# A change to a kernel

A Trainium2 kernel in raw Bass. Each change is traced through the code before it is run; then its result is given, and at the end why.

## The inputs

From the reference program:

~~~python
D_MODEL = 1024
BATCH = 1
SEQ = 256
DEPTH = 2
CHUNK = 64
N_A_LAYERS = max(1, DEPTH // 2)
N_B_LAYERS = DEPTH - N_A_LAYERS
N_HEADS = 16
HEAD_DIM = D_MODEL // N_HEADS
Q_BLOCK = 128
CONV_K = 31
N_EXPERTS = 16
N_GROUPS = 4
EXPERTS_PER_GROUP = N_EXPERTS // N_GROUPS
TOP_K = 2
D_EXPERT = D_MODEL
MOE_BLOCK = 256
ALPHA = (2.0 * DEPTH) ** 0.25
BETA = (8.0 * DEPTH) ** -0.25
LN_EPS = 1e-5
kernel_name = "yoco_conformer_fox_grouped_moe_deepnorm"
_drawn_inputs = setup_inputs
def setup_inputs(seed: int = 0) -> dict:
    key = jax.random.key(seed)
    ks = jax.random.split(key, 32)
    D, H, F, E = D_MODEL, N_HEADS, D_EXPERT, N_EXPERTS
    f32 = jnp.float32
    def nrm(i, shape, scale):
        return jax.random.normal(ks[i], shape, f32) * scale
    w_kvf = jnp.concatenate([
        nrm(20, (D, D), D ** -0.5),
        nrm(21, (D, D), BETA * D ** -0.5),
        nrm(22, (D, H), 0.1 * D ** -0.5)], axis=1)
    return {
        "x": nrm(0, (BATCH, SEQ, D), 1.0),
        "c": nrm(1, (BATCH, D), 1.0),
        "w_ada": nrm(2, (DEPTH, D, 6 * D), 0.1 * D ** -0.5),
        "b_ada": nrm(3, (DEPTH, 6 * D), 0.01),
        "ln_mix_g": 1.0 + nrm(4, (DEPTH, D), 0.02),
        "ln_mix_b": nrm(5, (DEPTH, D), 0.02),
        "ln_ffn_g": 1.0 + nrm(6, (DEPTH, D), 0.02),
        "ln_ffn_b": nrm(7, (DEPTH, D), 0.02),
        "w_pw1": nrm(8, (N_A_LAYERS, D, 2 * D), D ** -0.5),
        "b_pw1": nrm(9, (N_A_LAYERS, 2 * D), 0.01),
        "w_dw": nrm(10, (N_A_LAYERS, CONV_K, 1, D), CONV_K ** -0.5),
        "b_dw": nrm(11, (N_A_LAYERS, D), 0.01),
        "conv_ln_g": 1.0 + nrm(12, (N_A_LAYERS, D), 0.02),
        "conv_ln_b": nrm(13, (N_A_LAYERS, D), 0.02),
        "w_pw2": nrm(14, (N_A_LAYERS, D, D), BETA * D ** -0.5),
        "b_pw2": nrm(15, (N_A_LAYERS, D), 0.01),
        "w_ada_kv": nrm(16, (D, 2 * D), 0.1 * D ** -0.5),
        "b_ada_kv": nrm(17, (2 * D,), 0.01),
        "w_kvf": w_kvf,
        "b_f": 1.0 + 4.0 * jax.random.uniform(ks[23], (H,), f32),
        "w_q": nrm(24, (N_B_LAYERS, D, D), D ** -0.5),
        "w_o": nrm(25, (N_B_LAYERS, D, D), BETA * D ** -0.5),
        "router_w": nrm(26, (D, E), D ** -0.5),
        "router_b": nrm(27, (E,), 0.01),
        "w_gate": nrm(28, (DEPTH, E, D, F), D ** -0.5),
        "w_up": nrm(29, (DEPTH, E, D, F), D ** -0.5),
        "w_down": nrm(30, (DEPTH, E, F, D), BETA * F ** -0.5),
    }
def setup_inputs(seed=0):
    import zlib
    import numpy as np
    out = dict(_drawn_inputs(seed))
    spreads = {}
    factors = {'b_pw1': 3.617, 'conv_ln_g': 3.615, 'b_ada_kv': 4.046}
    for name, (base, spread) in spreads.items():
        noise = np.random.default_rng([zlib.crc32(name.encode()), seed]).standard_normal(out[name].shape)
        drawn = base * np.exp(spread * noise) if base else spread * noise
        out[name] = __import__('jax').numpy.asarray(drawn.astype(out[name].dtype))
    for name, factor in factors.items():
        out[name] = (out[name] * factor).astype(out[name].dtype)
    return out
~~~

## The kernel

This version passes the check below. Parts that the changes do not touch are left out, as marked.

~~~python
import collections
import math
from contextlib import ExitStack
import concourse.bass as bass
from concourse import mybir
F32 = mybir.dt.float32
I32 = mybir.dt.int32
ALU = mybir.AluOpType
ACT = mybir.ActivationFunctionType
AX = mybir.AxisListType
P = 128
BANK = 512
SLOTS = 32
STRIPS = 4
# ... lines 15 to 17 left out
def trunk_kernel(nc, x, c, w_ada, b_ada, ln_mix_g, ln_mix_b, ln_ffn_g, ln_ffn_b,
# ... lines 19 to 21 left out
    DEPTH, E, D, F = w_gate.shape
# ... lines 23 to 25 left out
    HD = D // HEADS
    GROUPS, PER = 4, 4
    TT = SEQ // P
    KD = D // P
    KH = KD // 2
# ... lines 31 to 34 left out
    QUART = D // STRIPS
    NC = QUART // P
# ... lines 37 to 81 left out
    def user(index):
        if index in BY_VECTOR:
            return "vector"
        return "expert" if any(first <= index < first + 6 * E for first in (L_MOE0, L_MOE1)) else "half"
# ... lines 86 to 95 left out
    pw1_cols = w_pw1[0].rearrange("(h p k) (v j f) -> j h p (k v) f", h=2, k=KH, v=2, f=PW1_F)
# ... lines 97 to 105 left out
    with ctx:
        def sb(name, shape, dt=F32):
            return ctx.enter_context(nc.sbuf_tensor(name, shape, dt))
        def sem(name):
            return ctx.enter_context(nc.semaphore(name))
        def slot(index):
            return ring[:, home[index], :] if home[index] < RING else spare
        ring = sb("ring", [P, RING, KH * D])
        xs = sb("xs", [P, TT, D])
        hs = sb("hs", [P, TT, D])
        work = sb("work", [P, 7168 + KD * SEQ])
# ... lines 117 to 124 left out
        ident = sb("ident", [P, P])
        before = sb("before", [P, P])
# ... lines 127 to 160 left out
        at = [0]
        def part(n, **kw):
            a = work[:, at[0]:at[0] + n]
            at[0] += n
            return a.rearrange(kw["to"], **{k: v for k, v in kw.items() if k != "to"}) if kw else a
        Xg = part(QUART)
        XT = part(QUART, to="p (c s) -> p c s", c=NC)
        hh = part(QUART)
        MOST = SEQ // SLOTS
        hhT_all = part(MOST * QUART)
        hhT = part(QUART, to="p (c s) -> p c s", c=NC)
        yb = part(QUART)
# ... lines 173 to 180 left out
        XM = work[:, at[0]:at[0] + QUART]
        r_ge = part(2 * GROUPS * PER * PER, to="p (r i j) -> p r i j", i=PER, j=PER)
        r_gt = part(2 * GROUPS * PER * PER, to="p (r i j) -> p r i j", i=PER, j=PER)
        g2b = part(QUART)
        assert at[0] <= 7168 + KD * SEQ - EXTRA * KH * D
        spare = work[:, 7168 + KD * SEQ - KH * D:7168 + KD * SEQ]
        parts = work[:, 0:2 * SEQ].rearrange("p (b t) -> p b t", b=2)
        at[0] = 0
# ... lines 189 to 195 left out
        at[0] = 0
# ... lines 197 to 202 left out
        at[0] = 7168 - SEQ
# ... lines 204 to 209 left out
        acc = QT.rearrange("p k t -> p (k t)")
        rT = xs[:, :, :].rearrange("p t d -> p (t d)").rearrange("p (k t) -> p k t", k=KD)
        at[0] = 3 * KD * SEQ
        ltok = part(TT * HEADS, to="p (t h) -> p t h", t=TT)
        rmax, nmax, rsum, rinv = (part(2 * HEADS, to="p (i s) -> p i s", i=PAIRS) for _ in range(4))
        PRT = [hflat[:, 4 * 3 * P:5 * 3 * P], part(3 * P)]
        assert at[0] <= 7168 - SEQ
        def diagonal(i, s):
            return (QT, KT)[s // 2][:, i, (s % 2) * P:(s % 2 + 1) * P]
        PS = ctx.enter_context(nc.psum_tensor("PS", [P, 8, BANK], F32))
        B_GATE, B_UP, B_Y, B_M = 4, 5, 6, 7
        gate_ps, up_ps, X_ps, XT_ps = (PS[:, b, 0:QUART] for b in (4, 5, 6, 7))
        hhT_ps, y_ps, GWT_ps = (PS[:, b, QUART:2 * QUART] for b in (4, 7, 6))
        def sums(t, s):
            at = QUART * (STRIPS * t + s) if STRIPS == 2 else BANK * s + QUART * t
            return PS[:, at // BANK, at % BANK:at % BANK + QUART]
        landed = [sem(f"landed{i}") for i in range(RING + EXTRA)]
        half_free = sem("half_free")
        expert_free = sem("expert_free")
        vector_free = sem("vector_free")
        consts = sem("consts")
        colrows_in = sem("colrows_in")
        c_in = sem("c_in")
        rows_zeroed = sem("rows_zeroed")
        rows_in = sem("rows_in")
        brow_in = sem("brow_in")
        acc_ready = sem("acc_ready")
        lncol_done = sem("lncol_done")
        lncol_in = sem("lncol_in")
        rT_ready = sem("rT_ready")
        router_in = sem("router_in")
        x_in = sem("x_in")
        x_done = sem("x_done")
        out_done = sem("out_done")
        dchain = sem("dchain")
        cols_turned = sem("cols_turned")
        cols_copied = sem("cols_copied")
        taps_spread = sem("taps_spread")
        taps_copied = sem("taps_copied")
        taps_zeroed = sem("taps_zeroed")
        stack_ready = sem("stack_ready")
        u_shifted = sem("u_shifted")
        shift_copied = sem("shift_copied")
        shift_used = sem("shift_used")
        c_acted = sem("c_acted")
        col_done = sem("col_done")
        col_copied = sem("col_copied")
        acol_part = sem("acol_part")
        acol_ready = sem("acol_ready")
        shift_ready = sem("shift_ready")
        n_half = sem("n_half")
        XT_begun = sem("XT_begun")
        x_kept = sem("x_kept")
        ada_done = sem("ada_done")
        ada_added = sem("ada_added")
        spread = sem("spread")
        spread_used = sem("spread_used")
        h_ready = sem("h_ready")
        h_turned = sem("h_turned")
        gain_kept = sem("gain_kept")
# ... lines 270 to 309 left out
        sil_ready = sem("sil_ready")
        hh_ready = sem("hh_ready")
# ... lines 312 to 365 left out
        def by_chunk(a):
            return a.rearrange("s (h p k) -> s h k p", h=2, k=KH)
        def sums_chunks(t, h):
            tile = PS[:, 2 * h:2 * h + 2, QUART * t:QUART * (t + 1)]
            return tile.rearrange("s b (p k) -> s b p k", k=KH)
        def hs_chunks(t, h):
            tile = hs[:, t, h * HALF:(h + 1) * HALF]
            return tile.rearrange("s (k b p) -> s b p k", b=2, k=KH)
        def chunks(tile, t):
            return tile[:, t, :].rearrange("s (h k p) -> s h k p", h=2, k=KH)
# ... lines 376 to 388 left out
        def _(sp):
            def load(index, source):
                if index in opens:
                    sp.wait_ge(logits_parted, 2 * opens[index] + 2)
                elif earlier[index] is not None:
                    freed = {"expert": expert_free, "half": half_free, "vector": vector_free}[user(earlier[index])]
# ... lines 395 to 434 left out
        def _(pool):
# ... lines 436 to 439 left out
            pool.memset(ident[:, :], 0.0).then_inc(consts, 1)
# ... lines 441 to 452 left out
            pool.affine_select(out=ident[:, :], in_=ident[:, :], compare_op=ALU.not_equal, fill=1.0, base=0,
# ... lines 454 to 468 left out
            pool.tensor_copy(row_or_one[:, :], ident[:, :]).then_inc(consts, 1)
# ... lines 470 to 472 left out
            for s in range(4):
                pool.tensor_copy(lane[32 * s:32 * s + 32, :], ident[32 * s:32 * s + 32, 32 * s:32 * s + 32]).then_inc(consts, 1)
# ... lines 475 to 484 left out
            for h in range(2):
                pool.dma_start(rw[:, KH * h:KH * (h + 1), :],
                              router_w[HALF * h:HALF * (h + 1), :].rearrange("(p k) e -> p k e", p=P)).then_inc(router_in, 16)
            pool.dma_start(rbias[:, :], router_b.rearrange("(o e) -> o e", o=1).to_broadcast([P, E])).then_inc(router_in, 16)
            for h in range(2):
                pool.dma_start(wf[:, KH * h:KH * (h + 1), :],
# ... lines 491 to 523 left out
        def _(act):
# ... lines 525 to 556 left out
            def copy_cols(bank, first, end):
# ... lines 558 to 560 left out
                act.activation(mcol[:, first:end, :, :].rearrange("p r v k -> p (r v k)").rearrange("p (r q j) -> p j q r", q=4, j=4),
                               PS[:, bank, 0:16 * n].rearrange("p (j q r) -> p j q r", j=4, q=4), ACT.Copy).then_inc(col_copied, 1)
            def keep_g2(l):
                act.wait_ge(g2_spread, l + 1)
                act.activation(g2b, PS[:, (7, 6)[l], BANK - QUART:BANK], ACT.Copy).then_inc(g2_kept, 1)
# ... lines 566 to 584 left out
                    for t in range(TT):
                        act.activation(chunks(hs, t)[:, 1], by_chunk(xs[:, t, :])[:, 1], ACT.Identity, bias=negm[:, t:t + 1],
                                       scale=rstd[:, t:t + 1]).then_inc(n_half, 1)
                    copy_cols(*columns_of)
                    if l == 0:
                        keep_g2(0)
            def moe(l):
                def residual_T(chunks_of, done):
                    for k in chunks_of:
                        last = act.activation(rT[:, k, :], PS[:, k // 2, (k % 2) * SEQ:(k % 2 + 1) * SEQ], ACT.Identity,
                                              bias=rescol[:, 2 + l, k:k + 1], scale=rescol[:, l, k:k + 1])
                    last.then_inc(done, 1)
                residual_T(range(2), rT_begun)
                act.wait_ge(logits_parted, 2 * l + 1)
                act.activation(parts[:, 0, :], PS[:, B_GATE, 0:SEQ], ACT.Copy).then_inc(parts_kept, 1)
                act.wait_ge(lmax_ready, l + 1)
                act.activation(r_ex[:, :, :], r_ex[:, :, :], ACT.Exp).then_inc(lexp_ready, 1)
                residual_T(range(2, KD), rT_ready)
                act.activation(warm[:, :], cact[:, 0:1], ACT.Silu)
                def take_x(n):
                    act.wait_ge(X_summed, n + l)
                    act.activation(Xg, X_ps, ACT.Copy).then_inc(X_copied, 1)
                def hidden_of(n, j):
                    act.wait_ge(gate_done, n)
                    act.activation(hh, gate_ps, ACT.Silu).then_inc(sil_ready, 1)
                    take_x(n + 1)
                    act.wait_ge(hh_turned, n)
                    act.activation(hhT_all[:, bass.ds(j * QUART, QUART)], hhT_ps, ACT.Copy).then_inc(hhT_kept, 1)
                def gated(n, j):
                    act.wait_ge(XT_copied, n + l)
                    act.activation(XT_all[:, bass.ds(j * QUART, QUART)], XT.rearrange("p c s -> p (c s)"), ACT.Copy).then_inc(XT_kept, 1)
                    take_x(n + 1)
                    act.wait_ge(gate_done, n)
                    act.activation(hhT_all[:, bass.ds(j * QUART, QUART)], gate_ps, ACT.Silu).then_inc(sil_ready, 1)
                def raised(n, j):
                    act.wait_ge(hh_turned, n)
                    act.activation(hhT_all[:, bass.ds(j * QUART, QUART)], hhT_ps, ACT.Copy).then_inc(hhT_kept, 1)
                def result_of(n, j):
                    act.wait_ge(hhT_kept, n + 1)
                    act.wait_ge(yb_copied, n)
                    act.activation(hhT.rearrange("p c s -> p (c s)"), hhT_all[:, bass.ds(j * QUART, QUART)],
                                   ACT.Copy).then_inc(hhT_copied, 1)
                act.wait_ge(routed, l + 1)
                take_x(act.snap(n_act) + 1)
                for e in range(E):
# ... lines 630 to 636 stand in the diff
                    else:
                        act.reg_add(u_act, n_act, 0)
                        with act.Fori(0, blocks) as j:
                            gated(act.snap(n_act) + 1, j)
                            act.reg_add(n_act, n_act, 1)
                        with act.Fori(0, blocks) as j:
                            raised(act.snap(u_act) + 1, j)
                            act.reg_add(u_act, u_act, 1)
                    with act.Fori(0, blocks) as j:
                        result_of(act.snap(m_act) + 1, j)
                        act.reg_add(m_act, m_act, 1)
            n_act = ctx.enter_context(act.register("blocks_act"))
            act.reg_mov(n_act, 0)
            u_act = ctx.enter_context(act.register("raised_act"))
            m_act = ctx.enter_context(act.register("results_act"))
            act.reg_mov(m_act, 0)
            act.wait_ge(cols_turned, 1)
            act.activation(colv[:, :, :], PS[:, 6, 0:KD * 40].rearrange("p (k r) -> p k r", r=40)[:, :, 0:NROWS],
                           ACT.Copy).then_inc(cols_copied, 1)
            copy_cols(5, 1, 2)
            act.wait_ge(col_copied, 1)
            copy_hT(mcol[:, 1, 1, :], mcol[:, 1, 0, :])
            def copy_taps():
                act.wait_ge(taps_spread, 1)
                spread4 = PS[:, 7, 0:4 * 64].rearrange("p (g k m) -> p g k m", g=4, k=KD)
                act.activation(taps4[:, :, :, 0:FOURS - 1], spread4[:, :, :, 0:FOURS - 1], ACT.Copy).then_inc(taps_copied, 1)
# ... lines 663 to 726 left out
            def probs(i):
# ... lines 728 to 730 left out
                for r in range(2):
                    for t in range(TT):
                        bank = 4 + 2 * (i % 2) + r
                        last = act.activation(PR[:, i % 2, r, (0, P)[t]:(P, 3 * P)[t]], PS[:, bank, (0, P)[t]:(P, 3 * P)[t]],
# ... lines 735 to 768 left out
        def _(pe):
# ... lines 770 to 779 left out
            def bias_rows(index, bank):
# ... lines 781 to 785 left out
                for q in range(4):
                    row = BIAS_KV + q if l is None else BIAS_ROW + 12 * l + 4 * g + q
                    of_one = q >= 2 if l is None else 2 * g + q // 2 in (1, 2, 4, 5)
                    from_row = (row_or_one if of_one else ident)[:, row:row + 1].to_broadcast([P, 32])
                    last = pe.matmul(PS[32 * q:32 * q + 32, bank, :], from_row, rows[:, :], start=(index == L_ADA1_G0),
                                     stop=False, tile_position=(0, 32 * q), skip_group_check=True)
            def ada_load(index, j, bank):
                if j == 2:
                    bias_rows(index, bank)
                arrived(index + j)
                for kk in range(2):
                    k = 2 * j + kk
                    for q in range(4):
                        last = pe.matmul(PS[32 * q:32 * q + 32, bank, :], cact[:, k:k + 1].to_broadcast([P, 32]),
                                         quarter(index + j, kk, 2)[:, q * BANK:(q + 1) * BANK],
                                         start=(k == 0), stop=(k == KD - 1), tile_position=(0, 32 * q),
                                         skip_group_check=True)
# ... lines 803 to 809 left out
            def ada(index, bank):
                for j in range(ADA_G):
                    ada_load(index, j, bank)
            spreads = [0]
            def spread_row(row, bank):
# ... lines 815 to 817 left out
                for i in range(2):
                    strip = slice(row(i) // 32 * 32, row(i) // 32 * 32 + 32)
                    last = pe.matmul(PS[:, bank + i, :], ident[strip, row(i):row(i) + 1].to_broadcast([32, P]), rows[strip, :],
                                     start=True, stop=True, tile_position=(strip.start, 0), skip_group_check=True)
# ... lines 822 to 825 left out
            def spread_g2(l):
                for q in range(STRIPS):
                    s, first, row = 2 + q // 2, QUART * (q % 2), 32 * (2 + q // 2) + 3 * l + 3
                    last = pe.matmul(PS[32 * q:32 * q + 32, (7, 6)[l], BANK - QUART:BANK],
                                     ident[32 * s:32 * s + 32, row:row + 1].to_broadcast([32, 32]),
                                     rows[32 * s:32 * s + 32, first:first + QUART], start=True, stop=True,
                                     tile_position=(32 * s, 32 * q), skip_group_check=True)
                last.then_inc(g2_spread, 1)
            def columns(bank, first, end):
                n = end - first
                for j in range(4):
                    last = pe.matmul(PS[:, bank, 4 * n * j:4 * n * (j + 1)].rearrange("p (q r) -> p q r", q=4), rows[:, j:BANK:4],
                                     ident[:, :].rearrange("p (q r) -> p q r", q=4)[:, :, first:end],
                                     start=True, stop=True, skip_group_check=True)
# ... lines 840 to 842 left out
            def spread_mod(l, v, bank):
                spread_row(lambda i: 32 * (2 * (v % 2) + i) + 1 + 3 * l + v // 2, bank)
            def spread_ln(n, l, bank):
                spread_row(lambda i: NORM_ROWS[i] + 2 * n + l, bank)
            hs_turned = [0]
            def turn_h(chunk, norms=None):
                for t in range(TT):
# ... lines 850 to 853 left out
                    for k in range(KD):
                        last = pe.transpose(PS[:, k // 2, (k % 2) * SEQ + t * P:(k % 2) * SEQ + (t + 1) * P],
                                            chunk(t, k), ident[:, :])
# ... lines 857 to 861 left out
            def h_there(k):
                by = (hT_by_act, hT_by_dve)[k // 2 % 2]
                pe.wait_ge(by, 2 * hs_turned[0] - 1 + k // KH)
# ... lines 865 to 867 left out
            def project(index, banks, done, chunk_ready=None, moving=hT, between=None, begun=False):
                for h in range(2):
# ... lines 870 to 872 left out
                    for kk in range(KH):
                        k = KH * h + kk
                        if chunk_ready is not None:
                            pe.wait_ge(chunk_ready, k + 1)
                        for t in range(TT):
                            for q in range(2):
                                last = pe.matmul(PS[:, banks + 2 * t + q, :], moving[:, k, t * P:(t + 1) * P],
                                                 quarter(index + h, kk, KH)[:, q * BANK:(q + 1) * BANK],
                                                 start=(k == 0 and not begun), stop=(k == KD - 1), skip_group_check=True)
# ... lines 882 to 887 left out
            def project_T(index, banks, done, between=()):
                for h in range(2):
                    arrived(index + h)
                    for kk in range(KH):
                        k = KH * h + kk
                        for f in range(KD):
                            last = pe.matmul(PS[:, banks + f // 2, (f % 2) * SEQ:(f % 2 + 1) * SEQ],
                                             quarter(index + h, kk, KH)[:, f * P:(f + 1) * P], hT[:, k, :],
                                             start=(k == 0 and f % 2 == 0), stop=(k == KD - 1),
                                             skip_group_check=True)
                            if k == f == 0:
                                behind(last)
                    if h == 0:
                        last.then_inc(half_free, 1)
                        for rows in between:
                            rows()
                last.then_inc(done, 1)
                owed[0] = 1
            def moe(index, l):
                pe.wait_ge(router_in, ROUTER)
                all_h_there()
                for kk in range(2):
                    for q in range(4):
                        last = pe.matmul(PS[32 * q:32 * q + 32, (B_GATE, B_M)[kk], 0:SEQ],
                                         rw[:, 2 * q:2 * q + 2, :].rearrange("p k e -> p (k e)"), hT[:, 2 * q + kk, :],
                                         start=True, stop=True, tile_position=(0, 32 * q), skip_group_check=True)
                    last.then_inc(logits_parted, 1)
                pe.wait_ge(parts_kept, l + 1)
                pe.wait_ge(parts_copied, l + 1)
                for t in range(TT):
                    for kk in range(2):
                        last = pe.matmul(PS[:, B_UP, 2 * E + t * E:2 * E + (t + 1) * E],
                                         parts[:, kk, t * P:(t + 1) * P], lane[:, kk * E:(kk + 1) * E],
                                         start=(kk == 0), stop=(kk == 1))
                last.then_inc(logits_done, 1)
                def residual():
                    pe.wait_ge(rT_ready, l + 1)
                    for t in range(TT):
                        for k in range(KD):
                            for half in range(2):
                                of = slice(64 * half, 64 * half + 64)
                                bank, at = 2 * (k // KH) + half, QUART * t + k % KH
                                pe.matmul(PS[:, bank, at:at + QUART - 3:KH], rT[of, k, t * P:(t + 1) * P], ident[of, of],
                                          start=(t == 0 and k % KH == 0), stop=True, tile_position=(64 * half, 0),
                                          skip_group_check=True)
                if l == 0:
                    pe.wait_ge(rT_begun, 1)
                    for j in range(2):
                        ada_load(L_ADAKV, j, 0)
                pe.wait_ge(sel_ready, l + 1)
                pe.matmul(PS[:, B_UP, 0:E], before[:, :], r_sel[:, 0, :], start=True, stop=True)
                pe.matmul(PS[:, B_UP, E:2 * E], ones[:, :], r_sel[:, 0, :], start=True, stop=False)
                pe.matmul(PS[:, B_UP, E:2 * E], before[:, :], r_sel[:, 1, :], start=False, stop=True)
                pe.matmul(PS[:, B_M, 0:E], ones[:, :], r_sel[:, 0, :], start=True, stop=False)
                pe.matmul(PS[:, B_M, 0:E], ones[:, :], r_sel[:, 1, :], start=False, stop=True).then_inc(pos_done, 1)
                if l == 0:
                    for j in range(2, ADA_G):
                        ada_load(L_ADAKV, j, 0)
                def sum_x(n):
                    pe.wait_ge(G_built, n + l)
                    for t in range(TT):
                        for q in range(STRIPS):
                            last = pe.matmul(X_ps[SLOTS * q:SLOTS * (q + 1), :], G[:, t, :],
                                             hs[:, t, q * QUART:(q + 1) * QUART], start=(t == 0),
                                             stop=(t == TT - 1), tile_position=(0, SLOTS * q),
                                             skip_group_check=True)
                            if t == q == 0:
                                behind(last)
                    last.then_inc(X_summed, 1)
                def turn_x(n):
                    pe.wait_ge(X_copied, n + l)
                    for cc in range(NC):
                        last = pe.transpose(XT_ps[:, cc * P:(cc + 1) * P], Xg[:, cc * P:(cc + 1) * P], ident[:, :])
                    last.then_inc(X_turned, 1)
                def strips(load, h, rows, dst, signal):
                    arrived(load + h)
                    for kk in range(KH):
                        q, cc = divmod(KH * h + kk, NC)
                        for s in range(STRIPS):
                            last = pe.matmul(dst[SLOTS * s:SLOTS * (s + 1), :], rows[:, cc, SLOTS * q:SLOTS * (q + 1)],
                                             quarter(load + h, kk, KH)[:, QUART * s:QUART * (s + 1)],
                                             start=(h == 0 and kk == 0), stop=(h == 1 and kk == KH - 1),
                                             tile_position=(0, SLOTS * s), skip_group_check=True)
                    last.then_inc(signal, 1)
                def turn_hh(n):
                    pe.wait_ge(hh_ready, n)
                    columns = hh.rearrange("s (p c) -> s c p", c=NC)
                    for cc in range(NC):
                        last = pe.transpose(hhT_ps[:, cc * P:(cc + 1) * P], columns[:, cc, :], ident[:, :])
                    last.then_inc(hh_turned, 1)
                def turn_gw(n):
                    pe.wait_ge(GW_built, n + l)
                    for t in range(TT):
                        last = pe.transpose(GWT_ps[:, t * P:(t + 1) * P],
                                            GW[0][:, t, :, :].rearrange("p r s -> p (r s)"), ident[:, :])
                    last.then_inc(GW_turned, 1)
                def combine(n, closes=False):
                    pe.wait_ge(yb_copied, n)
                    pe.wait_ge(GWT_copied, n)
                    for t in range(TT):
                        for s in range(STRIPS):
                            last = pe.matmul(sums(t, s),
                                      GWT[SLOTS * s:SLOTS * (s + 1), t * P:(t + 1) * P],
                                      yb[SLOTS * s:SLOTS * (s + 1), :], start=False,
                                      stop=(closes and t == TT - 1), tile_position=(SLOTS * s, 0),
                                      skip_group_check=True)
# ... lines 994 to 1007 left out
                def gated(last, load, before_all):
                    pe.wait_ge(XT_copied, last + (l + 1))
                    pe.wait_ge(hhT_kept, before_all + 1)
                    pe.wait_ge(sil_ready, last)
                    sum_x(last + 2)
                    strips(load, 0, XT, gate_ps, gate_half)
                    turn_x(last + 2)
                    strips(load, 1, XT, gate_ps, gate_done)
                def raised(n, load, kept, every):
                    pe.wait_ge(XU_ready, kept)
                    of_kept = XU.rearrange("p (c s) -> p c s", c=NC)
                    strips(load + 2, 0, of_kept, up_ps, up_half)
                    strips(load + 2, 1, of_kept, up_ps, up_done)
                    pe.wait_ge(hhT_kept, n)
                    pe.wait_ge(sil_ready, every)
                    turn_hh(n)
                def result_of(n, load):
                    turn_gw(n)
                    combine(n)
                    pe.wait_ge(hhT_copied, n)
                    pe.wait_ge(XT_copied, pe.snap(n_pe) + (l + 1))
                    strips(load + 4, 0, hhT, y_ps, down_half)
                    strips(load + 4, 1, hhT, y_ps, down_done)
                pe.wait_ge(routed, l + 1)
                pe.wait_ge(g2_kept, l + 1)
                sum_x(pe.snap(n_pe) + 1)
                turn_x(pe.snap(n_pe) + 1)
                for e in range(E):
                    blocks = pe.value_load(blocks_i[0:1, e:e + 1], min_val=1, max_val=MOST)
# ... lines 1037 to 1043 stand in the diff
                    else:
                        pe.reg_add(u_pe, n_pe, 0)
                        with pe.Fori(0, blocks):
                            gated(pe.snap(n_pe), index + 6 * e, pe.snap(u_pe))
                            pe.reg_add(n_pe, n_pe, 1)
                        with pe.Fori(0, blocks):
                            raised(pe.snap(u_pe) + 1, index + 6 * e, pe.snap(k_pe) + 1, pe.snap(n_pe))
                            pe.reg_add(u_pe, u_pe, 1)
                            pe.reg_add(k_pe, k_pe, 1)
                    if e == 0:
                        if l == 0:
                            pe.wait_ge(ada_added, 4)
                        residual()
                    with pe.Fori(0, blocks):
                        result_of(pe.snap(m_pe) + 1, index + 6 * e)
                        pe.reg_add(m_pe, m_pe, 1)
                combine(pe.snap(m_pe) + 1, closes=True)
            n_pe = ctx.enter_context(pe.register("blocks_pe"))
            pe.reg_mov(n_pe, 0)
            u_pe = ctx.enter_context(pe.register("raised_pe"))
            k_pe = ctx.enter_context(pe.register("kept_pe"))
            pe.reg_mov(k_pe, 0)
            m_pe = ctx.enter_context(pe.register("results_pe"))
            pe.reg_mov(m_pe, 0)
            pe.wait_ge(c_acted, 1)
            ada_load(L_ADA0_G0, 0, 4)
            pe.wait_ge(consts, CONSTS)
            pe.wait_ge(x_in, 16 * TT)
            turn_h(lambda t, k: by_chunk(xs[:, t, :])[:, k // KH, k % KH, :])
            for j in range(1, ADA_G):
                if j == ADA_G - 1:
                    pe.wait_ge(colrows_in, COLROWS)
                    for k in range(KD):
                        last = pe.transpose(PS[:, 6, k * 40:k * 40 + NROWS], colrows[0:NROWS, k * P:(k + 1) * P],
                                            ident[0:NROWS, 0:NROWS])
# ... lines 1079 to 1082 left out
            for f in range(KD):
                if f == 2:
                    pe.wait_ge(cols_copied, 1)
                    for q in range(4):
                        for s in range(4):
                            of_shift = colv[:, :, s:TAPS:4]
                            last = pe.matmul(PS[32 * s:32 * s + 32, 7, 64 * q:64 * (q + 1)].rearrange("p (k m) -> p k m", k=KD)[:, :, 0:of_shift.shape[2]],
                                             ident[:, 32 * q:32 * q + 32], of_shift, start=True, stop=True,
                                             tile_position=(0, 32 * s), skip_group_check=True)
                    last.then_inc(taps_spread, 1)
                if f == 3:
                    for j in range(4):
                        of_norms = ident[:, :].rearrange("p (q r) -> p q r", q=4)[:, 2:4, NORM_ROW % 32:NORM_ROW % 32 + 8]
                        last = pe.matmul(PS[:, 5, 16 * j:16 * (j + 1)].rearrange("p (h v) -> p h v", h=2), rows[:, j:BANK:4],
                                         of_norms, start=True, stop=True, skip_group_check=True)
# ... lines 1098 to 1105 left out
                for g in range(2):
                    for k in range(KD):
                        if f == g == 0 and k % 2 == 0:
                            h_there(k)
                        last = pe.matmul(PS[:, f % 4, g * SEQ:(g + 1) * SEQ],
                                         tile[:, k, g, (f % 2) * P:(f % 2 + 1) * P],
                                         hT[:, k, :], start=(k == 0), stop=(k == KD - 1), skip_group_check=True)
# ... lines 1113 to 1118 left out
            def shift_u(i):
                f = CONV_PE[i]
                pe.wait_ge(u_ready, f + 1)
                for q in range(4):
# ... lines 1123 to 1125 left out
                    for s in range(4):
                        last = pe.matmul(PS[32 * s:32 * s + 32, 5 + n % 3, 0:SHIFTED], ident[:, 32 * q:32 * q + 32],
                                         U[:, f, s:s + SHIFTED], start=True, stop=True, tile_position=(0, 32 * s),
                                         skip_group_check=True)
# ... lines 1130 to 1132 left out
            def conv_fours(i):
# ... lines 1134 to 1136 left out
                for m in range(FOURS):
                    for q in range(4):
                        last = pe.matmul(PS[32 * q:32 * q + 32, f % 4, 0:SEQ], stacks(i)[:, q, m, :],
                                         shifted(4 * i + q)[:, 4 * m:4 * m + SEQ], start=(m == 0), stop=(m == FOURS - 1),
                                         tile_position=(0, 32 * q), skip_group_check=True)
# ... lines 1142 to 1160 left out
            for t in range(TT):
                for q in range(2):
                    r = 32 * (2 * t + q)
                    pe.matmul(PS[:, 2 * t + q, :], ones[r:r + 1, :], brow[r:r + 1, q * BANK:(q + 1) * BANK],
                              start=True, stop=False, skip_group_check=True)
# ... lines 1166 to 1190 left out
            def sum_acc():
# ... lines 1192 to 1194 left out
                for q in range(4):
                    last = pe.matmul(PS[32 * q:32 * q + 32, 0, :], ones[:, 0:32], acc[:, q * BANK:(q + 1) * BANK],
                                     start=False, stop=True, tile_position=(0, 32 * q), skip_group_check=True)
# ... lines 1198 to 1203 left out
            for kk in range(2):
                for q in range(4):
                    last = pe.matmul(PS[32 * q:32 * q + 32, 2 + kk, 0:SEQ], wf[:, 2 * q:2 * q + 2, :].rearrange("p k e -> p (k e)"),
                                     hT[:, 2 * q + kk, :], start=True, stop=True, tile_position=(0, 32 * q),
                                     skip_group_check=True)
# ... lines 1209 to 1219 left out
            def query(i):
                if i >= 5:
                    pe.wait_ge(o_copied, i - 4)
                for k in range(KD):
                    if i == 0 and k % KH == 0:
                        arrived(L_WQ + k // KH)
# ... lines 1226 to 1229 left out
                    last = pe.matmul(PS[:, (i + 1) % 2, SEQ:2 * SEQ],
                                     quarter(L_WQ + k // KH, k % KH, KH)[:, i * P:(i + 1) * P], hT[:, k, :],
                                     start=(k == 0), stop=(k == KD - 1), skip_group_check=True)
                    if i == PAIRS - 1 and k == KH - 1:
# ... lines 1234 to 1239 left out
            for r in (0, HD):
                pe.matmul(PS[r:r + HEADS, 3, 0:P], ltok[:, 0, :], upto[:, :], start=True, stop=True,
                          tile_position=(0, r), skip_group_check=True)
                pe.matmul(PS[r:r + HEADS, 3, P:2 * P], ltok[:, 0, :], ones[:, :], start=True, stop=False,
                          tile_position=(0, r), skip_group_check=True)
                last = pe.matmul(PS[r:r + HEADS, 3, P:2 * P], ltok[:, 1, :], upto[:, :], start=False, stop=True,
                                 tile_position=(0, r), skip_group_check=True)
# ... lines 1247 to 1250 left out
            def scores(i):
# ... lines 1252 to 1254 left out
                for t in range(TT):
                    o, n = (0, P)[t], (t + 1) * P
                    for r in range(2):
                        h = slice(HD * r, HD * r + HD)
                        pe.matmul(PS[:, 4 + 2 * (i % 2) + r, o:o + n], QT[h, i, t * P:(t + 1) * P], KT[h, i, 0:n],
                                  start=True, stop=False, tile_position=(HD * r, 0), skip_group_check=True)
                    for r in range(2):
                        h = slice(HD * r, HD * r + HD)
                        one = HD * r + 2 * i + r
                        last = pe.matmul(PS[:, 4 + 2 * (i % 2) + r, o:o + n], ident[h, one:one + 1].to_broadcast([HD, P]),
                                         nfc[h, 0:n], start=False, stop=True, tile_position=(HD * r, 0),
                                         skip_group_check=True)
                last.then_inc(s_done, 1)
            def turn_probs(i):
# ... lines 1269 to 1271 left out
                for r in range(2):
                    for n in range(3):
                        last = pe.matmul(PS[:, 2 + r, n * P:(n + 1) * P], PR[:, i % 2, r, n * P:(n + 1) * P],
                                         diagonal(i, 2 * r + (0, 1, 1)[n]), start=True, stop=True, skip_group_check=True)
# ... lines 1276 to 1278 left out
            def weigh(i):
# ... lines 1280 to 1283 left out
                for n in range(3):
                    t, k = (0, 1, 1)[n], (0, 0, 1)[n]
                    for r in range(2):
                        h = 2 * i + r
                        last = pe.matmul(PS[HD * r:HD * r + HD, i % 2, t * P:(t + 1) * P], V[:, k, h * HD:(h + 1) * HD],
                                         PRT[r][:, n * P:(n + 1) * P], start=(n != 2), stop=(n != 1),
                                         tile_position=(0, HD * r), skip_group_check=True)
# ... lines 1291 to 1312 left out
        def _(dve):
# ... lines 1314 to 1329 left out
            def add_ada(row, bank):
# ... lines 1331 to 1334 left out
                dve.scalar_tensor_tensor(out=rows[:, :], in0=PS[:, bank, :], scalar=lane[:, row:row + 1],
# ... lines 1336 to 1340 left out
            def with_row(bank, dst, src, op, done=None):
                row = spread_banks(bank)
# ... lines 1343 to 1353 left out
            def close_sublayer(ada_next=None, done=None):
# ... lines 1355 to 1399 left out
                for t in range(TT):
                    link(dve.scalar_tensor_tensor(out=xs[:, t, :].rearrange("p (b n) -> p b n", b=STRIPS),
                                                  in0=PS[:, 0:STRIPS, QUART * t:QUART * (t + 1)], scalar=mv[:, t, 0:1],
# ... lines 1403 to 1416 left out
            def moe(l):
# ... lines 1418 to 1487 left out
                                                     ALU.is_equal, ALU.mult)
                    last.then_inc(GW_begun, 1)
                    dve.wait_ge(GW_begun, n + l)
                    dve.tensor_tensor(GW[0], GW[0], GW[1], ALU.add).then_inc(GW_built, 1)
                def take_xT(n):
                    dve.wait_ge(X_turned, n + l)
                    to = XT.rearrange("p c (q s) -> p c q s", q=STRIPS)
                    over = [acol[:, (OF_FFN0, OF_FFN1)[l], i, :].rearrange("p (q c) -> p c q", c=NC).unsqueeze(3).to_broadcast([P, NC, STRIPS, SLOTS])
                            for i in range(2)]
                    dve.tensor_tensor(to, XT_ps.rearrange("p (c q s) -> p c q s", c=NC, q=STRIPS), over[0], ALU.mult).then_inc(XT_begun, 1)
                    dve.wait_ge(XT_begun, n + l)
                    dve.tensor_tensor(to, to, over[1], ALU.add).then_inc(XT_copied, 1)
                def next_block(n):
                    for i in range(2):
                        last = dve.tensor_scalar(place[i][:, :], place[i][:, :], float(SLOTS), None, ALU.subtract)
                    last.then_inc(moved_on, 1)
                    dve.wait_ge(moved_on, n)
                    build_G(n + 1)
                def take_xT_late(n, kept):
                    dve.wait_ge(X_turned, n + (l + 1))
                    split = lambda tile: tile.rearrange("p (c q s) -> p c q s", c=NC, q=STRIPS)
                    over = [acol[:, (OF_FFN0, OF_FFN1)[l], i, :].rearrange("p (q c) -> p c q", c=NC).unsqueeze(3).to_broadcast([P, NC, STRIPS, SLOTS])
                            for i in range(2)]
                    dve.tensor_tensor(split(XM), split(XT_ps), over[0], ALU.mult).then_inc(XT_begun, 1)
                    dve.wait_ge(XT_begun, n + (l + 1))
                    dve.wait_ge(XT_kept, kept)
                    dve.wait_ge(gate_done, n)
                    dve.tensor_tensor(XT.rearrange("p c (q s) -> p c q s", q=STRIPS), split(XM), over[1], ALU.add).then_inc(XT_copied, 1)
                def raised(n, j):
                    dve.tensor_copy(XU, XT_all[:, bass.ds(j * QUART, QUART)]).then_inc(XU_ready, 1)
                    dve.wait_ge(up_done, n)
                    dve.tensor_tensor(hh, hhT_all[:, bass.ds(j * QUART, QUART)], up_ps, ALU.mult).then_inc(hh_ready, 1)
                def hidden_of(n):
                    next_block(n)
                    dve.wait_ge(up_done, n)
                    dve.wait_ge(sil_ready, n)
                    dve.tensor_tensor(hh, hh, up_ps, ALU.mult).then_inc(hh_ready, 1)
                    take_xT(n + 1)
                def result_of(n):
                    for i in range(2):
                        last = dve.tensor_scalar(late[i][:, :], late[i][:, :], float(SLOTS), None, ALU.subtract)
                    last.then_inc(late_on, 1)
                    dve.wait_ge(GW_turned, n)
                    dve.wait_ge(combined, n)
                    dve.tensor_copy(GWT, GWT_ps).then_inc(GWT_copied, 1)
                    dve.wait_ge(late_on, n)
                    build_GW(n + 1)
                    dve.wait_ge(down_done, n)
                    dve.tensor_tensor(yb, y_ps, g2b, ALU.mult).then_inc(yb_copied, 1)
                build_G(dve.snap(n_dve) + 1)
                dve.tensor_tensor(r_hit[:, :, :], r_pos[:, :, :],
                                  place[0][:, :].unsqueeze(2).to_broadcast([P, TT, E]), ALU.is_equal).then_inc(weighed, 1)
                dve.wait_ge(weighed, WEIGHED * l + 1)
                dve.tensor_tensor(r_hit[:, :, :], r_hit[:, :, :], r_wn[:, :, :], ALU.mult).then_inc(weighed, 1)
                dve.wait_ge(weighed, WEIGHED * l + 2)
                dve.tensor_reduce(share[0][:, :], r_hit[:, :, :], AX.X, ALU.add).then_inc(weighed, 1)
                dve.tensor_tensor(r_wn[:, :, :], r_wn[:, :, :], r_hit[:, :, :], ALU.subtract).then_inc(weighed, 1)
                dve.wait_ge(weighed, WEIGHED * l + 4)
                dve.tensor_reduce(share[1][:, :], r_wn[:, :, :], AX.X, ALU.add).then_inc(weighed, 1)
                for i in range(2):
                    dve.tensor_copy(late[i][:, :], place[i][:, :]).then_inc(weighed, 1)
                dve.wait_ge(weighed, WEIGHED * (l + 1))
                take_xT(dve.snap(n_dve) + 1)
                if l == 0:
                    add_ada(ROW_KV, 0)
# ... lines 1553 to 1559 stand in the diff
                    else:
                        dve.reg_add(u_dve, n_dve, 0)
                        with dve.Fori(0, blocks):
                            next_block(dve.snap(n_dve) + 1)
                            take_xT_late(dve.snap(n_dve) + 1, dve.snap(k_dve) + 1)
                            dve.reg_add(n_dve, n_dve, 1)
                            dve.reg_add(k_dve, k_dve, 1)
                        with dve.Fori(0, blocks) as j:
                            raised(dve.snap(u_dve) + 1, j)
                            dve.reg_add(u_dve, u_dve, 1)
                    with dve.Fori(0, blocks):
                        result_of(dve.snap(m_dve) + 1)
                        dve.reg_add(m_dve, m_dve, 1)
            n_dve = ctx.enter_context(dve.register("blocks_dve"))
            dve.reg_mov(n_dve, 0)
            u_dve = ctx.enter_context(dve.register("raised_dve"))
            k_dve = ctx.enter_context(dve.register("kept_dve"))
            dve.reg_mov(k_dve, 0)
            m_dve = ctx.enter_context(dve.register("results_dve"))
            dve.reg_mov(m_dve, 0)
            dve.memset(U[:, :, 0:PAD], 0.0)
            link(dve.memset(U[:, :, PAD + SEQ:PAD + SEQ + 1], 0.0))
            dve.memset(taps4[96:P, :, :, FOURS - 1:FOURS], 0.0).then_inc(taps_zeroed, 1)
            dve.wait_ge(consts, CONSTS)
            dve.wait_ge(rows_in, ROWS)
            add_ada(1, 4)
            dve.wait_ge(col_copied, 1)
# ... lines 1587 to 1710 left out
            def diagonals(i):
                dve.wait_ge(exp_done, i + 1)
                link(dve.reciprocal(rinv[:, i, :], rsum[:, i, :]))
                for n in range(4):
                    last = dve.tensor_scalar(diagonal(i, n), ident[:, :], rinv[:, i, n:n + 1], None, ALU.mult)
# ... lines 1716 to 1751 left out
~~~

## The check

Each version is built for the chip and then run in the instruction-level simulator with its race detector on. The run must end, and the outputs must be finite and agree with the reference within bounds. A version can fail by a data race, a semaphore race, a deadlock, NaN or inf, wrong values, a read of memory that it has not written, or a refusal by the build. The simulator fills memory that was never written with NaN and refuses most reads of bytes that still belong to an earlier tile.

## Change 1, to the kernel above

~~~diff
--- before.py
+++ after.py
@@ -630,7 +630,7 @@
                     blocks = act.value_load(blocks_i[0:1, e:e + 1], min_val=1, max_val=MOST)
                     if e == 1 and l == 0:
                         copy_cols(B_UP, ROW_KV, ROW_KV + 1)
-                    if e < E - 1:
+                    if e == 0:
                         with act.Fori(0, blocks) as j:
                             hidden_of(act.snap(n_act) + 1, j)
                             act.reg_add(n_act, n_act, 1)
@@ -1037,7 +1037,7 @@
                     if e == 1 and l == 0:
                         columns(B_UP, ROW_KV, ROW_KV + 1)
                         pe.wait_ge(col_copied, 3)
-                    if e < E - 1:
+                    if e == 0:
                         with pe.Fori(0, blocks):
                             hidden_of(pe.snap(n_pe) + 1, index + 6 * e)
                             pe.reg_add(n_pe, n_pe, 1)
@@ -1553,7 +1553,7 @@
                 build_GW(dve.snap(m_dve) + 1)
                 for e in range(E):
                     blocks = dve.value_load(blocks_i[0:1, e:e + 1], min_val=1, max_val=MOST)
-                    if e < E - 1:
+                    if e == 0:
                         with dve.Fori(0, blocks):
                             hidden_of(dve.snap(n_dve) + 1)
                             dve.reg_add(n_dve, n_dve, 1)
~~~

### Trace

1. The diff, hunk by hunk.
 - ACT: `if e < E - 1` becomes `if e == 0`. Experts 1..14 move from `hidden_of` to `gated` and `raised`, touching `XT_all`, `hhT_all`, `XT_kept`, `sil_ready`, `hhT_kept`.
 - PE: the same test; `gated`/`raised` touch banks 4 to 7, `XU`, `k_pe`, `u_pe`.
 - DVE: the same test; `take_xT_late` and `raised` touch `XM`, `XT`, `XU`, `XT_all`, `hh`, `k_dve`.

2. Do the three engines still agree on trip counts? All three use the same condition and the same `blocks_i` entry. With e=0 of 2 blocks and e=1 of 1, n=2 on entry to e=1, `u_*`=2, `k_*`=0. DVE waits `XT_kept` 1, ACT supplies 1, PE waits `XU_ready` 1, DVE supplies 1. `k_pe` and `k_dve` are zeroed once and carry through both layers, as these semaphores do. The counts close.

3. Does `XT` hold the next expert's rows? After e=1, `take_xT_late(n)` leaves block n+1 there: `XT_ps` times `over[0]`, plus `over[1]`, the arithmetic of `take_xT`. It waits `XT_kept` and `gate_done n`, so ACT's copy and PE's strips precede the overwrite. `XM` overlies `r_ge`, whose printed definition is routing scratch. No wrong value follows here.

4. Bank 7: `y_ps` is read by DVE into `yb`, then the next expert's `turn_x` writes `XT_ps` in that bank. PE's `sum_x(last + 2)` first waits `G_built`, which DVE raises in `next_block`, behind the `yb` multiply and a `moved_on` wait. In the other direction, `result_of` waits `XT_copied` at `n_pe + l + 1`. This closes.

5. Bank 4: `gate_ps` shares it with `hhT_ps`. `gated` waits `hhT_kept` at `before_all + 1`; `raised` waits `sil_ready` at `every` before `turn_hh`. Bank 6: `combine` waits `GWT_copied` before a later `sum_x`. Both close.

6. `XT_all` reuse from e to e+1: DVE reads it in `raised` before `hh_ready`; PE turns `hh` and raises `hh_turned`; ACT waits that before it reaches the next `gated`. This closes. The definition of `XT_all` is left out, so any overlap with other storage cannot be tested.

7. `hhT_all`: does DVE's product wait for ACT's Silu? ACT's `gated` runs `act.activation(hhT_all[...], gate_ps, ACT.Silu).then_inc(sil_ready, 1)` after `gate_done`. DVE's `raised` runs `dve.wait_ge(up_done, n)` and then reads `hhT_all[...]`; it has no `sil_ready` wait. Within `raised`, the order must therefore arrive through `up_done`.

8. A three-block expert, n=11..13. PE's `gated` for 12 waits `sil_ready` 11, and for 13 waits 12. Thus `up_done` 11 lies behind Silu 11. PE's first `raised` then waits `sil_ready` 13 before `turn_hh`, so the second and third `up_done` lie behind every Silu. All three reads are ordered.

9. A one-block expert, n=11. PE's `gated(10)` waits `sil_ready` 10 and finishes gate strips with `gate_done` 11, which releases ACT's Silu 11. `raised` waits `XU_ready`, runs both up strips, raises `up_done` 11, and only afterwards executes `pe.wait_ge(sil_ready, every)` with 11. DVE reads `hhT_all[0:256]` as soon as `up_done` 11 arrives.

10. Is there an indirect order? DVE also waited `gate_done` 11, `XT_kept` and `X_turned`. `XT_kept` and ACT's `X_copied` both come before Silu in `gated`; `gate_done` is Silu's own input. None covers its completion. ACT and DVE have independent queues, so the write and the read are unordered. The duration of the up strips makes a stale value unlikely, but duration is no edge.

11. When did this matter before? Only for expert 15, and only if it had one block. Now it applies to experts 1..14 in both layers. With 256 tokens, TOP_K 2 and 16 experts the mean is 32 tokens, equal to `SLOTS`, so among fourteen more experts single-block ones are very likely. The starting code's pass fits an expert 15 with at least two blocks in each layer, though its counts are not printed.

12. Deadlock: weight release sits in left-out lines; the printed half and done signals still rise once per block per matrix on both paths. PE, ACT and DVE waits form no cycle: `G_built`, `X_summed`, `X_copied`, `X_turned`, `XT_copied` run forward.

13. Forecast: the first fault expected is the race between ACT's Silu write and DVE's read of `hhT_all` in a single-block expert. Numbers would probably still agree. The remaining doubt is the routing counts and the left-out lines.

Verdict before the run: it fails with a data race (chance of passing: 36 in 100).

### Result

The version failed with a data race.

~~~text
RaceCondition: Single-core race (core 0)
READ(work) without proper synchronization with prior op WRITE(work) which is Activation instruction #107, but this READ is only synchronized with Activation instructions through #106.
Prior Instruction I-1654 : ACT Activation out=[dt.float32@work_set:R[Activation_tmp_1652][[9216, 128], [1, 256]]] in=[dt.float32@PS_set+2048:[[4096, 128], [1, 256]], 0, 1, 0] func=ActivationFunctionType.Silu  update:S[sil_ready]++1
Current Instruction I-13100 : DVE TensorTensor out=[dt.float32@work_set+512:[[9216, 128], [1, 256]]] in=[dt.float32@work_set:R[DVE_tmp_13105][[9216, 128], [1, 256]], dt.float32@PS_set+2560:[[4096, 128], [1, 256]]] op=AluOpType.mult  update:S[hh_ready]++1
~~~

## Trying a fix

Step 9 found this fault: the unordered pair is ACT's Silu write I-1654, ACT instruction #107, and DVE's product I-13100, ordered only through #106. DVE's `raised` must itself wait for `sil_ready` at `n`; the printed `hidden_of` on DVE already does.

~~~diff
--- before.py
+++ after.py
@@ -1517,4 +1517,5 @@
                     dve.tensor_copy(XU, XT_all[:, bass.ds(j * QUART, QUART)]).then_inc(XU_ready, 1)
                     dve.wait_ge(up_done, n)
+                    dve.wait_ge(sil_ready, n)
                     dve.tensor_tensor(hh, hhT_all[:, bass.ds(j * QUART, QUART)], up_ps, ALU.mult).then_inc(hh_ready, 1)
                 def hidden_of(n):
~~~

ACT raises `sil_ready` once per block, so count `n` covers the Silu of the slice DVE reads; later increments follow the counted ones on ACT. No deadlock should come of it, since that Silu needs only `gate_done` and earlier `gated` steps, none of which waits for DVE's `raised`. The remaining risk is a second fault in the left-out release lines or in paths that so far ran only for expert 15. Chance of passing: 83 in 100.

The patched version failed with a data race.

~~~text
RaceCondition: Single-core race (core 0)
WRITE(xs) without proper synchronization with prior op READ(xs) which is PE instruction #3947, but this WRITE is only synchronized with PE instructions through #3946.
Prior Instruction I-9279 :  PE Matmult wait:S[rT_ready]>=2 out=[dt.float32@PS_set:[[4096, 128], [4, 64]]] in=[dt.float32@ident_set:[[128, 64], [1, 64]], dt.float32@xs_set:[[2048, 64], [1, 128]]] start_tensor_calc=True stop_tensor_calc=True tile_size=(64, 128) tile_position=(0, 0) 
Current Instruction I-3220 : ACT Activation out=[dt.float32@xs_set:R[Activation_tmp_3218][[2048, 128], [1, 256]]] in=[dt.float32@work_set+256:[[9216, 128], [1, 256]], 0, 1, 0] func=ActivationFunctionType.Copy  update:S[XT_kept]++1
~~~

### A second try, on top of the first

The first fault no longer shows; another that it hid now does. PE instruction #3947, I-9279, reads `xs` after `rT_ready` 2: it belongs to `residual()` of layer 1, since `rT` overlies `xs`. ACT's I-3220, the copy into `XT_all` raising `XT_kept`, writes `xs` and is ordered only through PE #3946. PE runs `residual()` after expert 0's hidden loop and before its `result_of`. Moving expert 1 to `gated` lets ACT write straight after expert 0; its `XT_copied` wait covers only the earlier `turn_x`. In layer 0 `copy_cols` likely waits for PE's `columns`. ACT needs an edge from PE behind `residual()`. `GW_turned` rises once per result, first after `residual()`, and `m_act` counts expert 0's results, so waiting for that count before expert 1 suffices.

~~~diff
--- before.py
+++ after.py
@@ -636,4 +636,6 @@
                             act.reg_add(n_act, n_act, 1)
                     else:
+                        if e == 1:
+                            act.wait_ge(GW_turned, act.snap(m_act))
                         act.reg_add(u_act, n_act, 0)
                         with act.Fori(0, blocks) as j:
~~~

The wait puts every `XT_all` copy behind expert 0's last `turn_gw`, hence behind all residual matmuls; DVE's reads follow through `XT_kept`. It should not deadlock: ACT has already supplied expert 0's `hhT_copied`, and PE reaches that transpose without anything from expert 1. The count matches DVE's `GW_turned` wait in both layers. What remains is a further overlap in the left-out definitions of `XT_all` and `XU`, which weighs moderately. Chance of passing: 77 in 100.

The patched version passed the check.

The run confirms both waits together, not either hunk alone, nor behaviour on a chip, where the patched version was not run. They cure the faults. The second is wider than the fault needs: ACT's `gated` of expert 1 waits for expert 0's last `turn_gw`, not only for `residual()`. Try 1's "must itself wait" is false: PE could wait `sil_ready` before the up strips. Its "none of which waits for DVE's `raised`" holds within one expert; a later expert's steps stand behind ACT's `hh_turned` wait in the earlier expert's `raised`. `copy_cols` ordering layer 0 is a guess at left-out lines.

## Why change 1 failed

Two faults follow one rule. The Trainium skill's architecture overview says that engines synchronise only through semaphores and that unsynchronised access to the same memory is a real hazard.

Before the change, experts 0 to 14 took `hidden_of`, whose product on DVE waits `sil_ready`. Expert 15 alone took the split path, likely with at least two blocks there; its counts are not printed. A chip could read stale bytes after the change; that was not run.

The second fault concerns storage used twice: the new writer must be ordered behind the old reader's last read. Before the change, expert 1 ran `hidden_of`, in which ACT waits `hh_turned`. PE raises that for expert 1 only after `residual()`, and the Trainium skill's page on TensorE says that matmuls complete in program order. ACT's copies for expert 15 therefore came behind the reads of `rT`. With the change, ACT's first such copy precedes that wait.

The trace in hindsight. The forecast named the first fault rightly. Step 9 decided it, with the one-block expert, and step 10 closed the indirect routes. Step 8's count for several blocks also holds. Step 5 is right that bank 6 closes, but names the wrong wait: the closing `combine` waits one count above the number of results, so the `GWT_copied` wait of `combine(n)` does not cover the copy of result n. The later `sum_x` is ordered by `G_built`, which DVE raises after that copy.

Step 11 estimated the block counts from a mean of 32 tokens and guessed expert 15's; the result settles that an unordered read occurs, without printing a count.

Step 6 traced the reuse of `XT_all` between experts, but left its overlap with other storage open, since its definition is left out. The run of the first try settled that: `XT_all` lies in `xs`, where the printed `rT` also lies, so a second race stood behind the first. Step 12 left the weight release open. The pass of the patched version shows no fault there, but does not print the left-out lines.

To carry over. When a split-loop path is extended to more loop cases, trace a trip count of one: an order that comes only from the next block's wait is then missing, so look for another wait, direct or through a chain, between the producer's write and the consumer's read. Then ask what else used the path's storage before its new first use, and which wait or chain of waits puts that last use first.
